# A change to a kernel

A Trainium2 kernel in raw Bass. Each change is traced through the code before it is run; then its result is given, and at the end why.

## The inputs

From the reference program:

~~~python
D_MODEL = 2048
BATCH = 1
SEQ = 256
DEPTH = 1
HEAD_DIM = 64
N_MIX_HEADS = D_MODEL // HEAD_DIM
A_HEADS = 3 * N_MIX_HEADS // 8
B_GROUPS = N_MIX_HEADS // 4
C_HEADS = N_MIX_HEADS - A_HEADS - B_GROUPS
A_WIDTH = A_HEADS * HEAD_DIM
B_WIDTH = B_GROUPS * HEAD_DIM
C_WIDTH = C_HEADS * HEAD_DIM
D_MIX = A_WIDTH + B_WIDTH + C_WIDTH
DILATED_PATTERNS = ((128, 1), (512, 4), (2048, 16))
BLOCK = 128
REL_BUCKETS = 32
REL_MAX_DISTANCE = 2048
CHUNK = 128
W_LORA = 64
A_LORA = 64
G_LORA = 256
C_LORA = W_LORA + A_LORA + G_LORA
C_IN_COLS = 3 * C_WIDTH + C_LORA
RWKV_GN_EPS = 64e-5
MEM_TOKENS = 256
MEM_HEADS = 4
MEM_HEAD_DIM = 128
MEM_INNER = MEM_HEADS * MEM_HEAD_DIM
D_FF = 5632
CONV_WIDTH = 3
IN_COLS = 3 * A_WIDTH + 2 * B_WIDTH + C_IN_COLS
NORM_EPS = 1e-6
NEG_INF = -1e30
DEPTH_2 = 2
HEAD_DIM_2 = 128
WINDOW = 128
RMS_EPS = 1e-6
NEG_INF_2 = -1e30
SWA_HEADS = 8
SWA_KV_HEADS = 2
SWA_WIDTH = SWA_HEADS * HEAD_DIM_2
SWA_KV_WIDTH = SWA_KV_HEADS * HEAD_DIM_2
def setup_inputs(seed=0):
    out = dict(first_inputs(seed))
    for name, value in second_inputs(seed + 1).items():
        if name != "x":
            out[name + "_2"] = value
    return out
def setup_inputs(seed=0):
    import zlib
    import numpy as np
    out = dict(_drawn_inputs(seed))
    spreads = {}
    factors = {'rwkv_a0': 3.366,
     'rwkv_k_k': 8.0,
     'rwkv_ln_bias': 8.0,
     'ffn_conv_b': 7.701,
     'norm_g_2': 8.0,
     'swa_sink_2': 8.0,
     'mla_q_norm_2': 8.0,
     'mla_w_uq_2': 3.237,
     'mla_kv_norm_2': 8.0,
     'diff_lambda_2': 2.766,
     'diff_subln_2': 8.0,
     'final_norm_2': 2.865}
    for name, (base, spread) in spreads.items():
        noise = np.random.default_rng([zlib.crc32(name.encode()), seed]).standard_normal(out[name].shape)
        drawn = base * np.exp(spread * noise) if base else spread * noise
        out[name] = jnp.asarray(drawn.astype(out[name].dtype))
    for name, factor in factors.items():
        out[name] = (out[name] * factor).astype(out[name].dtype)
    return out
~~~

## The kernel

This version passes the check below. Parts that the changes do not touch are left out, as marked.

~~~python
from contextlib import ExitStack
import math
import numpy as np
import concourse.bass as bass
from concourse import mybir
F32 = mybir.dt.float32
F32R = mybir.dt.float32r
I32 = mybir.dt.int32
ALU = mybir.AluOpType
ACT = mybir.ActivationFunctionType
AX = mybir.AxisListType
P = 128
# ... lines 13 to 16 left out
HD = 64
A_H, B_G, C_H = 12, 8, 12
A_W, B_W, C_W = A_H * HD, B_G * HD, C_H * HD
# ... lines 20 to 85 left out
def rounds(n):
    for _ in range(n):
        yield
def after(n, part):
    yield from rounds(n)
    yield from part
def spaced(part, pauses):
    for n in pauses:
        yield from rounds(n)
# ... lines 95 to 110 left out
def hybrid_two_blocks(nc, I, out):
    with ExitStack() as ctx:
# ... lines 113 to 235 left out
        class Group:
            def __init__(self, st, c, i=None):
# ... lines 238 to 241 left out
                self.first = st.unit(c)
                self.g = self.plus(2, c)
            def plus(self, by, k):
                return k if self.i is None else self.i * by + k
            def unit(self, k):
                return self.plus(2 * self.st.units, self.first + k)
            def slot_filled(self, j):
                return self.plus(8 * self.st.units, 16 * ((self.first + j) // 4 + 1))
            def number(self, k):
                return self.plus(2, self.st.G + self.c + k)
        def end_of(st):
            return Group(st, st.groups - 1)
        def load_units(sp, q, first=0, end=None):
            st = q.st
            for j in range(first, end or st.units):
                slot = (q.first + j) % 4
                if q.first + j >= 4:
# ... lines 259 to 268 left out
        def split_hi(act, q, j):
            st, slot = q.st, (q.first + j) % 4
            if st is ST_UP:
                act.wait_ge(right_landed[slot], q.plus(32, 16 * (q.c + 1)))
            act.wait_ge(landed[slot], q.slot_filled(j))
            if q.first + j >= 2:
                act.wait_ge(unit_used, q.unit(j - 1))
            act.activation(w_hi[:, slot % 2, :st.n], raw[:, slot, :st.n], ACT.Copy).then_inc(hi_made, 1)
        def split_lo(dve, q, j):
            st, slot = q.st, (q.first + j) % 4
# ... lines 279 to 287 left out
        def group_scalar(act, q, before=None, made=0):
# ... lines 289 to 299 left out
        def group_vector(dve, q, before=None, made=0, between=iter(())):
# ... lines 301 to 331 left out
        def products_scalar(act, st, before=None, made=0, more=False, opening=None, ahead=None, ends=True):
# ... lines 333 to 339 left out
        def products_vector(dve, st, before=None, made=0, more=False, opening=None, ahead=None, scale=iter(())):
# ... lines 341 to 355 left out
        def multiply(pe, q, j, row=None, ready=None):
            st, bank, slot = q.st, (2 * q.parity, 2 * q.parity + 1), (q.first + j) % 2
# ... lines 358 to 368 left out
            if st.tok:
                c0, n = st.tok
                at_once = bool(st.ch)
                for t in range(TB):
                    for k in range(st.kb):
                        kk = j * st.kb + k
                        o = PS[:, bank[1], t * n:(t + 1) * n] if at_once else PS[:, bank[t], :n]
                        hi, lo = st.left(kk) if st.left else (h_hi[:, kk, :], h_lo[:, kk, :])
                        last = three_pass(pe, o, hi[:, t * P:(t + 1) * P], lo[:, t * P:(t + 1) * P],
                                          wh[:, k, c0:c0 + n], wl[:, k, c0:c0 + n], kk == 0 and not (at_once and t),
                                          kk == end, at_once)
                    if t == 0 and st.early is not None and q.c == st.groups - 1 and j == st.units - 1:
                        last.then_inc(first_rows, 1)
            if st.wide is not None:
                c0, n = st.ch
                for c in range(n // P):
# ... lines 385 to 388 left out
                    cs = slice(c0 + c * P, c0 + (c + 1) * P)
                    sums = PS[:, q.bank + c, :].rearrange("p (a n) -> p a n", a=2)
                    for k in range(st.kb):
                        kk = j * st.kb + k
                        pe.matmul(sums, wh[:, k, cs], h_both[:, :, kk, :], start=kk == 0, stop=False, skip_group_check=True)
                    for k in range(st.kb):
                        kk = j * st.kb + k
                        last = pe.matmul(sums[:, 0, :], wl[:, k, cs], h_hi[:, kk, :], start=False, stop=kk == end,
                                         skip_group_check=True)
            elif st.ch:
                c0, n = st.ch
                for c in range(n // P):
                    for k in range(st.kb):
                        kk = j * st.kb + k
                        o = PS[:, bank[c // 2], (c % 2) * S:(c % 2 + 1) * S]
                        cs = slice(c0 + c * P, c0 + (c + 1) * P)
                        last = three_pass(pe, o, wh[:, k, cs], wl[:, k, cs], h_hi[:, kk, :], h_lo[:, kk, :],
                                          kk == 0 and c % 2 == 0, kk == end, True)
            last.then_inc(unit_used, 1)
        def multiply_highs_first(pe, q, hi_ready, lo_ready, turn):
            st, bank, slot = q.st, (2 * q.parity, 2 * q.parity + 1), q.first % 2
# ... lines 410 to 418 left out
            if st.tok:
                c0, n = st.tok
                rows = [(PS[:, bank[1], t * n:(t + 1) * n] if at_once else PS[:, bank[t], :n], slice(t * P, (t + 1) * P),
                         slice(c0, c0 + n), not (at_once and t)) for t in range(TB)]
            if st.ch:
                c0, n = st.ch
                for c in range(n // P):
                    cs = slice(c0 + c * P, c0 + (c + 1) * P)
# ... lines 427 to 431 left out
            for k in range(st.kb):
                hi_ready(k)
                for o, ts, ns, first in rows:
                    pe.matmul(o, h_hi[:, k, ts], wh[:, k, ns], start=k == 0 and first, stop=False, skip_group_check=True)
                    pe.matmul(o, h_hi[:, k, ts], wl[:, k, ns], start=False, stop=False, skip_group_check=True)
                for o, _, cs, first in blocks:
                    pe.matmul(o, wh[:, k, cs], h_hi[:, k, :], start=k == 0 and first, stop=False, skip_group_check=True)
# ... lines 439 to 493 left out
        def wide_sums(q, half, c0=0, n=4):
            return PS[:, q.bank + c0:q.bank + c0 + n, half * S:(half + 1) * S]
# ... lines 496 to 674 left out
        def quarters_add_job():
            j = Steps(norm_chain, dve="sum mean x0 x1 x2 x3", pool="rstd")
# ... lines 677 to 913 left out
        def prepare_tensor(pe):
            yield from rounds(4)
# ... lines 916 to 929 left out
        def prepare_scalar(act):
            yield from rounds(4)
# ... lines 932 to 963 left out
        sgu = Steps(Chain(new, "sgu"),
                    pe="w0 w1 mix0 mix1", act="w0c w1c gelu0 gelu1 sq nsq", pool="w0m w1m var nvar",
                    dve="mean0 mean1 mean c0 c1 sq1 varm n0 n1 add00 gate00 add01 gate01 add10 gate10 add11 gate11 nsq1 nms x0 x1")
# ... lines 967 to 973 left out
        def gating_tensor(pe):
# ... lines 975 to 986 left out
            yield from rounds(7)
# ... lines 988 to 1001 left out
        def gating_scalar(act):
# ... lines 1003 to 1013 left out
            yield from rounds(3)
            act.wait_ge(sgu.dve, sgu["c0"])
            norm_part_scalar(act, z_b[:, 0, B_W:], cat[:, 0, A_W:A_W + B_W], sgu_stats["ssq"]).then_inc(sgu.act, 1)
            yield from rounds(8)
# ... lines 1018 to 1020 left out
        def gating_vector(dve):
            st = sgu_stats
            yield from rounds(6)
# ... lines 1024 to 1034 left out
            dve.wait_ge(sgu.dve, sgu["c1"])
# ... lines 1036 to 1046 left out
            yield from rounds(3)
            for n in range(2):
                dve.wait_ge(sgu.pe, sgu[f"mix{n}"])
                c0, wide = A_W + 4 * n * HD, 4 * HD
                bias = ar(SBIAS, B_G)[:, 4 * n:4 * n + 4].unsqueeze(2).to_broadcast([P, 4, HD])
                for t_ in range(TB):
                    dve.tensor_tensor(cat[:, t_, c0:c0 + wide].rearrange("p (g n) -> p g n", g=4),
# ... lines 1054 to 1056 left out
                    dve.tensor_tensor(cat[:, t_, c0:c0 + wide], cat[:, t_, c0:c0 + wide],
# ... lines 1058 to 1086 left out
        MASKS, PAIR = 5632, 5632
        GUP, YT, LE = 4096, 6144, ((sp_, 6144), (rw, 7680))
        LNG, LNB = 0, C_W
        gup = rw(GUP, 2, C_W)
        yt = rw(YT, TB, C_W)
        level0_t = ar(MASKS + 7 * P, P)
        HEAD_TWO = LORA + C_W
        head_two, all_ones = rw(HEAD_TWO, 2), rw(HEAD_TWO + 2, P)
        pair_mask = rw(PAIR, 512).bitcast(I32)
        RATE = math.exp(-0.5)
        def level_mask(l):
            return ar(MASKS + P * l, P)
        def bc4(m):
            return m.unsqueeze(1).to_broadcast([P, 4, P])
        def lane_of(name, banks, mem, mats, rr, sa, s1, solve, le):
            at_, first = mem
            return dict(name=name, chain=Chain(new, name), banks=banks, mats=mats, kk=at_(first, S), a=at_(first + S, S),
                        bt=at_(first + 2 * S, S), R=rr[0](rr[1], 2, P), SA=sa[0](sa[1], 2, P), S1=s1[0](s1[1], P),
                        X=solve[0](solve[1], 4, P), XT=solve[0](solve[1] + 512, 4, P),
                        U=solve[0](solve[1] + 1024, 4, P), L=le[0](le[1], S), E=le[0](le[1] + S, S),
                        plus=col(2), minus=col(2), end=col(1), norm=col(2 * TB), mean=col(2 * TB), var=col(2 * TB))
        rk_lanes = [lane_of("rk0", (4, 5), (sd, 2048), sd(0, 4, 4, P), (sd, 2816), (sd, 3072), (sd, 3328), (sd, 3456),
                            LE[0]),
                    lane_of("rk1", (6, 7), (sd, 7040), sd(4992, 4, 4, P), (rw, 3584), (rw, 3840), (sd, 7808), (rw, 2048),
                            LE[1]),
                    lane_of("rk2", (0, 1), (sp_, 0), sp_(4096, 4, 4, P), (sp_, 768), (sp_, 1024), (ar, 5376), (sp_, 1280),
                            (sp_, 6656))]
        zeros = []
        two_early, ones_early = ar(22288, 2), z_v[:, 0, 384:512]
        early_rooms = [dict(kk=zc[:, 12 + 2 * n, :], a=zc[:, 13 + 2 * n, :], u0=at_[0], u1=at_[1], L=at_[2], E=at_[3])
                       for n, at_ in enumerate((
                           (ar(Z_QK + 2048, S), ar(Z_QK + 2048 + S, S), ar(Z_QK + 2048 + 2 * S, S), ar(Z_QK + 2048 + 3 * S, S)),
                           (cat[:, 0, 0:S], cat[:, 0, S:2 * S], cat[:, 0, 2 * S:3 * S], z_v[:, 1, 0:S]),
                           (cat[:, 1, 0:S], cat[:, 1, S:2 * S], cat[:, 1, 2 * S:3 * S], ar(Z_QK + 2048 + 3 * S, S))))]
        one_minus_ka, bonus = col(CB), col(2 * C_H)
        bonus3 = bonus.rearrange("p (t h) -> p t h", t=TB)
        rk_start = Steps(Chain(new, "rk_start"), dve="ka", pool="mask0 mask0_t")
        FIN_DVE, FIN_POOL = "fmean fmeans fcent fvar fvars fscale fgain fbonus fout", "fvb fvbb frstd"
        rk_jobs = {}
        for b in range(CB):
            lane = rk_lanes[b % 3]
            inside = b >= 3
            if b == 3:
                zeros += [Steps(lane_["chain"], pool="products diagonal state") for lane_ in rk_lanes]
            j = Steps(lane["chain"],
                      pe="low lora nsum nbc bonus0 bonus pair0 pair1 pair2 pair3 bt mt "
                         + " ".join((f"xt{l} " if l > 1 else "") + f"m{l} n{l}" for l in range(1, 7))
                         + " s0r s0m state s1r s1m out" + (" fgate" if inside else ""),
                      act="sig_e sig_a sq nb end f0 f1 g0 g1 h0 h1 hh btc " + " ".join(f"xc{l}" for l in range(2, 7))
                          + " r0 st0 st1 r1 y0 y1" + (" fsq" if inside else ""),
                      pool="npow" + (" " + FIN_POOL if inside else ""),
                      dve="l0 l1 kk ka kmod nmax kkn ru akk plus minus end0 end1 bon be kE rg al c0 c1 c2 c3 x0 xt0s "
                          + " ".join(f"u{l} x{l}s" for l in range(1, 7)) + " sa0 sa1" + (" " + FIN_DVE if inside else ""))
            j.lane, j.b, j.first, j.inside = lane, b, b < 3, inside
            U = lane["U"]
            j.room = early_rooms[b] if j.first else dict(
                kk=lane["kk"], a=lane["a"], L=lane["L"], E=lane["E"], u0=U[:, 0:2, :].rearrange("p i t -> p (i t)"),
                u1=U[:, 2:4, :].rearrange("p i t -> p (i t)"))
            j.bank = (6, 7, 5)[b] if j.first else lane["banks"][1]
            j.low = j.bank if j.first else lane["banks"][0]
            j.two, j.ones = (two_early, ones_early) if j.first else (head_two, all_ones)
            rk_jobs[b] = j
        def low_solved(j, l):
            return j[f"x{l - 1}s"] if l > 1 else j["xt0s"]
        def own(bank, c=0):
            return PS[:, bank, :].rearrange("p (q n) -> p q n", n=HD)[:, 4 * c:4 * c + 4:3, :]
        def two(ap):
            return ap.rearrange("p (h n) -> p h n", h=2)
        def block_views(j):
            lane, b = j.lane, j.b
            return lane, *lane["banks"], zc[:, b, :], zc[:, CB + b, :], slice(b * P, (b + 1) * P)
        def open_tensor(pe, j):
            u0, u1, B = j.room["u0"], j.room["u1"], j.bank
            if j.first:
                pe.wait_ge(lora_early, 64)
                pe.wait_ge(prep.act, prep["tanh"])
                if j.b == 2:
                    pe.wait_ge(sgu.act, sgu["w1c"])
                up, at = z_v[:, 0, :], j.b * P
            else:
                pe.wait_ge(lora_in, 48)
                pe.wait_ge(j.dve, j.dve0)
                pe.wait_ge(j.act, j.act0)
                up, at = raw_flat, LORA + j.b * P
            pe.matmul(PS[:, j.low, 0:S], up[0:HD, at:at + P], zc[0:HD, 18, :], start=True, stop=True).then_inc(j.pe, 1)
            if j.low == B:
                pe.wait_ge(j.pe, j["low"])
            pe.matmul(PS[:, B, S:2 * S], up[HD:P, at:at + P], zc[HD:P, 18, :], start=True, stop=True).then_inc(j.pe, 1)
            yield
            pe.wait_ge(j.act, j["sq"])
            pe.matmul(PS[:, B, 0:2], u0[:, 0:P], j.two, start=True, stop=True)
            pe.matmul(PS[:, B, 2:4], u0[:, P:2 * P], j.two, start=True, stop=True).then_inc(j.pe, 1)
            yield
            pe.wait_ge(j.act, j["nb"])
            pe.transpose(PS[:, B, 0:P], u1[:, 0:P], ident[:, :])
            pe.transpose(PS[:, B, P:2 * P], u1[:, P:2 * P], ident[:, :]).then_inc(j.pe, 1)
            yield
            pe.wait_ge(j.dve, j["ru"])
            for t_ in range(TB):
                pe.matmul(PS[:, B, S + 2 * t_:S + 2 * t_ + 2], u0[:, t_ * P:(t_ + 1) * P], j.two, start=True,
                          stop=True).then_inc(j.pe, 1)
            yield
        def open_scalar(act, j):
            (a, kk, u0, u1, L, E), B = (j.room[n] for n in ("a", "kk", "u0", "u1", "L", "E")), j.bank
            plus, minus, end, norm = (j.lane[n] for n in ("plus", "minus", "end", "norm"))
            act.wait_ge(j.pe, j["lora"])
            if j.first:
                act.wait_ge(prep.pe, prep[f"v{j.b}"])
                act.wait_ge(prep.dve, prep["m6"])
            act.activation(u0, PS[:, j.low, 0:S], ACT.Sigmoid, bias=par("w0", j.b)).then_inc(j.act, 1)
            act.activation(a, PS[:, B, S:2 * S], ACT.Sigmoid, bias=par("a0", j.b)).then_inc(j.act, 1)
            yield
            act.wait_ge(j.dve, j["kk"])
            act.activation(u0, kk, ACT.Square).then_inc(j.act, 1)
            yield
            act.wait_ge(j.pool, j["npow"])
            act.wait_ge(j.dve, j["kmod"])
# ... lines 1204 to 1206 left out
            act.wait_ge(j.dve, j["end1"])
# ... lines 1208 to 1210 left out
            elif j.b == 2:
                act.wait_ge(rk_jobs[0].dve, rk_jobs[0]["al"])
            for c in range(TB):
                cs = slice(c * P, (c + 1) * P)
                act.activation(E[:, cs], L[:, cs], ACT.Exp, scale=RATE, bias=minus[:, c:c + 1]).then_inc(j.act, 1)
            act.wait_ge(j.pe, j["nbc"])
            for c in range(TB):
                cs = slice(c * P, (c + 1) * P)
                act.activation(u1[:, cs], L[:, cs], ACT.Exp, scale=-RATE, bias=plus[:, c:c + 1]).then_inc(j.act, 1)
            yield
            act.wait_ge(j.pe, j["bonus"])
            for c in range(TB):
                act.activation(u0[:, c * P + 1:(c + 1) * P], L[:, c * P:(c + 1) * P - 1], ACT.Exp, scale=-RATE,
                               bias=plus[:, c:c + 1]).then_inc(j.act, 1)
            act.activation(u0.rearrange("p (c t) -> p c t", c=TB)[:, :, 0], plus, ACT.Exp).then_inc(j.act, 1)
            yield
        def open_vector(dve, j):
            (a, kk, u0, u1, L, E), B = (j.room[n] for n in ("a", "kk", "u0", "u1", "L", "E")), j.bank
            plus, minus, end, norm = (j.lane[n] for n in ("plus", "minus", "end", "norm"))
            r, k = zc[:, j.b, :], zc[:, CB + j.b, :]
            if j.first:
# ... lines 1232 to 1236 left out
            if j.first:
                dve.wait_ge(prep.pe, prep[f"v{j.b}"])
            dve.tensor_scalar(kk, k, par("k_k", j.b), None, ALU.mult).then_inc(j.dve, 1)
            yield
            dve.wait_ge(j.act, j["sig_a"])
            if j.first:
                dve.wait_ge(rk_start.dve, rk_start["ka"])
            dve.tensor_scalar(u1, a, par("k_a", j.b), one_minus_ka[:, j.b:j.b + 1], ALU.mult, ALU.add).then_inc(j.dve, 1)
            dve.wait_ge(j.dve, j["ka"])
# ... lines 1246 to 1251 left out
            dve.tensor_tensor(kk, kk, PS[:, B, 0:S], ALU.mult).then_inc(j.dve, 1)
            dve.scalar_tensor_tensor(out=u0, in0=r, scalar=par("r_k", j.b), in1=k, op0=ALU.mult, op1=ALU.mult)               .then_inc(j.dve, 1)
            dve.wait_ge(j.dve, j["kkn"])
            dve.tensor_tensor(a, a, kk, ALU.mult).then_inc(j.dve, 1)
            mid = L.rearrange("p (c t) -> p c t", c=TB)[:, :, 63]
            dve.tensor_scalar(plus, mid, RATE, None, ALU.mult).then_inc(j.dve, 1)
            dve.tensor_scalar(minus, mid, -RATE, None, ALU.mult).then_inc(j.dve, 1)
            dve.wait_ge(j.dve, j["plus"])
            dve.tensor_scalar(end, L[:, P - 1:P], -RATE, plus[:, 0:1], ALU.mult, ALU.add).then_inc(j.dve, 1)
            dve.wait_ge(j.dve, j["end0"])
            dve.tensor_tensor(end, end, minus[:, 1:2], ALU.add).then_inc(j.dve, 1)
# ... lines 1263 to 1271 left out
            dve.tensor_tensor(kk, kk, u0, ALU.mult).then_inc(j.dve, 1)
# ... lines 1273 to 1275 left out
        def qk_scalar(act, q):
            if q.c == 2:
                act.wait_ge(rk_jobs[0].dve, rk_jobs[0]["al"])
            qk_to_scalar(act, q)
        def qk_vector(dve, q):
            if q.c == 2:
                dve.wait_ge(rk_jobs[2].dve, rk_jobs[2]["al"])
            qk_to_vector(dve, q)
        def v0_scalar(act, q):
            act.wait_ge(rk_jobs[2].pe, rk_jobs[2]["lora"])
            act.wait_ge(rk_jobs[2].dve, rk_jobs[2]["l1"])
            v0_to_scalar(act, q)
        def v0_vector(dve, q):
            dve.wait_ge(rk_jobs[1].dve, rk_jobs[1]["al"])
# ... lines 1290 to 1293 left out
        def opened(part, e, pauses):
            return together(*[after(n, spaced(part(e, rk_jobs[b]), pauses)) for b, n in enumerate(EARLY)])
# ... lines 1296 to 1300 left out
            return opened(open_vector, dve, (3, 0, 1, 2, 2))
        def recur_tensor(pe, j):
            lane, A, B, r, k, bs = block_views(j)
            mats, X, XT, U, bt = (lane[n] for n in ("mats", "X", "XT", "U", "bt"))
            R, SA, S1, a, kk = lane["R"], lane["SA"], lane["S1"], j.room["a"], j.room["kk"]
            zero = zeros[rk_lanes.index(lane)]
            psA = PS[:, A, :].rearrange("p (i t) -> p i t", i=4)
            psB = PS[:, B, :].rearrange("p (i t) -> p i t", i=4)
            if j.first:
                pe.wait_ge(act_evac, ST_V0.G1)
                pe.wait_ge(dve_evac, ST_V0.G1)
                pe.wait_ge(sgu.act, sgu["nsq"])
                pe.wait_ge(sgu.dve, sgu["x1"])
                for b in range(3):
                    pe.wait_ge(rk_jobs[b].dve, rk_jobs[b]["bon"])
            else:
                yield from spaced(open_tensor(pe, j), (0, 0, 1, 0))
                yield
            pe.wait_ge(j.dve, j["al"])
            for c in range(2):
                cs = slice(c * P, c * P + P)
                if c:
                    pe.wait_ge(j.dve, j["c1"])
                for n, (left, right) in enumerate(((a, kk), (a, r), (k, kk), (k, r))):
                    for h in range(2):
                        rows = slice(HD * h, HD * h + HD)
                        last = pe.matmul(PS[:, (A, B)[h], n * P:(n + 1) * P], left[rows, cs], right[rows, cs], start=True,
                                         stop=True)
                        if n == 3:
                            last.then_inc(j.pe, 1)
                yield
            pe.wait_ge(j.dve, j["c3"])
            pe.transpose(PS[:, B, 0:P], a[:, 0:P], ident[:, :])
            pe.transpose(PS[:, B, P:2 * P], k[:, 0:P], ident[:, :]).then_inc(j.pe, 1)
            for i in range(4):
                last = pe.transpose(PS[:, A, i * P:(i + 1) * P], mats[:, i, 0, :], ident[:, :])
            last.then_inc(j.pe, 1)
            yield
            for l in range(1, 7):
                pe.wait_ge(j.dve, low_solved(j, l))
                if l > 1:
                    for i in range(4):
                        last = pe.transpose(psB[:, i, :], X[:, i, :], ident[:, :])
                    last.then_inc(j.pe, 1)
                for i in range(4):
                    last = pe.matmul(psA[:, i, :], mats[:, i, 0, :], X[:, i, :], start=True, stop=True)
                last.then_inc(j.pe, 1)
                yield
                pe.wait_ge(j.dve, j[f"u{l}"])
                pe.wait_ge(j.act, j[f"xc{l}"] if l > 1 else j["btc"])
                for i in range(4):
                    if l < 6:
                        last = pe.matmul(psB[:, i, :], XT[:, i, :], U[:, i, :], start=True, stop=True)
                    else:
                        last = pe.matmul(psA[:, i, :], U[:, i, :], XT[:, i, :], start=True, stop=True)
                last.then_inc(j.pe, 1)
                yield
            for c in range(2):
                if c:
                    pe.wait_ge(j.act, j["st1"])
                else:
                    pe.wait_ge(prep.act, prep["vt2"])
                    pe.wait_ge(zero.pool, zero["state"])
                for h in range(2):
                    o = PS[:, B, h * P:(h + 1) * P]
                    last = pe.matmul(o, mats[:, 2 * c + h, 2, :], vt[:, c, bs], start=True, stop=c == 0)
                    if c:
                        last = pe.matmul(o, kk[:, P:2 * P], S1, start=False, stop=True)
                last.then_inc(j.pe, 1)
                pe.wait_ge(j.act, j[f"r{c}"])
                pe.wait_ge(j.dve, j["x6s"])
                for h in range(2):
                    last = pe.matmul(PS[:, A, h * P:(h + 1) * P], XT[:, 2 * c + h, :], R[:, c, :], start=True, stop=True)
                last.then_inc(j.pe, 1)
                yield
                if c == 0:
                    pe.wait_ge(j.dve, j["sa0"])
                    pe.matmul(PS[:, B, 0:P], bt[:, 0:P], SA[:, 0, :], start=True, stop=False)
                    pe.matmul(PS[:, B, 0:P], bt[:, P:2 * P], vt[:, 0, bs], start=False, stop=True).then_inc(j.pe, 1)
                    yield
            pe.wait_ge(j.dve, j["sa1"])
            for i in range(4):
                c, o = i // 2, PS[:, B, i * P:(i + 1) * P]
                pe.matmul(o, mats[:, i, 1, :], SA[:, c, :], start=True, stop=False)
                last = pe.matmul(o, mats[:, i, 3, :], vt[:, c, bs], start=False, stop=c == 0)
                if c:
                    last = pe.matmul(o, r[:, P:2 * P], S1, start=False, stop=True)
            last.then_inc(j.pe, 1)
            yield
        def recur_scalar(act, j):
            lane, A, B, r, k, bs = block_views(j)
            XT, bt, R, S1, end = (lane[n] for n in ("XT", "bt", "R", "S1", "end"))
            psB = PS[:, B, :].rearrange("p (i t) -> p i t", i=4)
            if not j.first:
                yield from spaced(open_scalar(act, j), (0, 0, 0, 1, 0))
            yield
            yield
            act.wait_ge(j.pe, j["bt"])
            act.activation(bt, PS[:, B, 0:2 * P], ACT.Copy).then_inc(j.act, 1)
            yield
            for l in range(1, 7):
                if l > 1:
                    act.wait_ge(j.pe, j[f"xt{l}"])
                    act.activation(XT, psB, ACT.Copy).then_inc(j.act, 1)
                yield
                yield
            for c in range(2):
                act.wait_ge(j.pe, j[f"s{c}r"])
                act.activation(two(R[:, c, :]), own(B), ACT.Copy, scale=-1.0).then_inc(j.act, 1)
                yield
                if c == 0:
                    act.wait_ge(j.pe, j["state"])
                    for h in range(2):
                        hs = slice(HD * h, HD * h + HD)
                        act.activation(S1[hs, hs], PS[hs, B, hs], ACT.Copy, scale=end[hs, :]).then_inc(j.act, 1)
                    yield
            act.wait_ge(j.pe, j["out"])
            for c in range(TB):
                act.activation(two(yt[:, c, bs]), own(B, c), ACT.Copy).then_inc(j.act, 1)
            yield
        def recur_vector(dve, j):
            lane, A, B, r, k, bs = block_views(j)
            mats, X, XT, U, SA = (lane[n] for n in ("mats", "X", "XT", "U", "SA"))
            zero = zeros[rk_lanes.index(lane)]
            psA = PS[:, A, :].rearrange("p (i t) -> p i t", i=4)
            psB = PS[:, B, :].rearrange("p (i t) -> p i t", i=4)
            if not j.first:
                opening = open_vector(dve, j)
                yield
                next(opening)
                yield
                next(opening)
                next(opening)
                yield
                yield
                next(opening)
                yield
                next(opening)
                yield
            if j.first:
                dve.wait_ge(zero.pool, zero["diagonal"])
                dve.wait_ge(masks_in, 32)
            for i in range(4):
                dve.wait_ge(j.pe, j[f"pair{i}"])
                dve.copy_predicated(mats[:, i, :, :].rearrange("p m t -> p (m t)"), pair_mask, PS[:, (A, B)[i % 2], :])\
                   .then_inc(j.dve, 1)
                if i % 2:
                    yield
            dve.wait_ge(j.pe, j["mt"])
            if j.first:
                dve.wait_ge(rk_start.pool, rk_start["mask0_t"])
            dve.tensor_tensor(X, psA, bc4(level_mask(0)), ALU.mult).then_inc(j.dve, 1)
            dve.tensor_tensor(XT, mats[:, :, 0, :], bc4(level0_t), ALU.mult).then_inc(j.dve, 1)
            yield
            for l in range(1, 7):
                yield
                dve.wait_ge(j.pe, j[f"m{l}"])
                dve.tensor_tensor(U, psA, bc4(level_mask(l)), ALU.mult).then_inc(j.dve, 1)
                yield
                dve.wait_ge(j.pe, j[f"n{l}"])
                if l < 6:
                    dve.tensor_tensor(X, X, psB, ALU.add).then_inc(j.dve, 1)
                else:
                    dve.tensor_tensor(XT, XT, psA, ALU.add).then_inc(j.dve, 1)
            for c in range(2):
                dve.wait_ge(j.pe, j[f"s{c}m"])
                dve.tensor_copy(two(SA[:, c, :]), own(A)).then_inc(j.dve, 1)
                yield
                if c == 0:
                    yield
            yield
        def norm_gpsimd(pool, j):
            pool.wait_ge(j.dve, j["nmax"])
            power_minus_half(pool, j.lane["norm"], 2 * TB).then_inc(j.pool, 1)
        def recur_gpsimd(pool, j):
            if not j.first:
                yield
                yield
                norm_gpsimd(pool, j)
                yield from rounds(4)
            yield from rounds(22)
        def by_head(ap):
            return ap.rearrange("p c (h n) -> p c h n", h=2)
        def over(c):
            return c.rearrange("p (c h) -> p c h", c=TB).unsqueeze(3).to_broadcast([P, TB, 2, HD])
        def seg(c):
            return c.rearrange("p (c h) -> p c h", c=TB)
        def rows2(m):
            return m.rearrange("p (c n) -> p c n", c=TB)
        def finish_tensor(pe, j, made, bank, at=0):
            bs = slice(made.b * P, (made.b + 1) * P)
            pe.wait_ge(g_up_in, 16)
            pe.wait_ge(made.act, made["y1"])
            if j is not made:
                pe.wait_ge(j.dve, j.dve0)
            for c in range(TB):
                for k_ in range(2):
                    last = pe.matmul(PS[:, bank, at + c * P:at + (c + 1) * P], zc[:, 19 + k_, c * P:(c + 1) * P], gup[:, k_, bs],
                                     start=k_ == 0, stop=k_ == 1)
            last.then_inc(j.pe, 1)
            yield
            yield
            yield
            yield
        def finish_scalar(act, j, made, sq):
            yt_b = yt[:, :, made.b * P:(made.b + 1) * P]
            yield
            act.wait_ge(j.dve, j["fcent"])
            act.activation(rows2(sq), yt_b, ACT.Square).then_inc(j.act, 1)
            yield
            yield
            yield
        def finish_vector(dve, j, made, bank, mean, var, sq, vb_, at0=0, gates_made=None):
            b = made.b
            bs = slice(b * P, (b + 1) * P)
            yb, out_ = yt[:, :, bs], cat[:, :, A_W + B_W + b * P:A_W + B_W + (b + 1) * P]
            y4 = by_head(yb)
            def wide(at):
                return ar(at + b * P, P).unsqueeze(1).to_broadcast([P, TB, P])
            dve.wait_ge(made.act, made["y1"])
            dve.tensor_reduce(seg(mean), y4, AX.X, ALU.add).then_inc(j.dve, 1)
            dve.wait_ge(j.dve, j["fmean"])
            dve.tensor_scalar(mean, mean, 1.0 / HD, None, ALU.mult).then_inc(j.dve, 1)
            dve.wait_ge(j.dve, j["fmeans"])
            dve.tensor_tensor(y4, y4, over(mean), ALU.subtract).then_inc(j.dve, 1)
            yield
            yield
            dve.wait_ge(j.act, j["fsq"])
            dve.tensor_reduce(seg(var), by_head(rows2(sq)), AX.X, ALU.add).then_inc(j.dve, 1)
            dve.wait_ge(j.dve, j["fvar"])
            dve.tensor_scalar(var, var, 1.0 / HD, GN_EPS, ALU.mult, ALU.add).then_inc(j.dve, 1)
# ... lines 1532 to 1538 left out
            dve.wait_ge(j.dve, j["fgain"])
            dve.tensor_tensor(yb, yb, rows2(vb_), ALU.add).then_inc(j.dve, 1)
            dve.wait_ge(j.pe, j["fgate"])
            if gates_made:
                dve.wait_ge(gates_made.pe, gates_made["fgate"])
            dve.wait_ge(j.dve, j["fbonus"])
            dve.tensor_tensor(out_, yb, PS[:, bank, at0:at0 + S].rearrange("p (c n) -> p c n", c=TB), ALU.mult).then_inc(j.dve, 1)
            yield
        def finish_gpsimd(pool, j, made, var, vb_):
            b = made.b
            v = vt[:, :, b * P:(b + 1) * P]
            pool.wait_ge(made.act, made["y1"])
            pool.wait_ge(made.dve, made["sa1"])
            if j is not made:
                pool.wait_ge(j.dve, j.dve0)
                pool.wait_ge(j.pe, j.pe0)
            pool.tensor_tensor(by_head(rows2(vb_)), by_head(v),
                               bonus3[:, :, 2 * b:2 * b + 2].unsqueeze(3).to_broadcast([P, TB, 2, HD]),
                               ALU.mult).then_inc(j.pool, 1)
            pool.wait_ge(ln_in, 32)
            pool.wait_ge(j.pool, j["fvb"])
            pool.tensor_tensor(rows2(vb_), rows2(vb_), ar(LNB + b * P, P).unsqueeze(1).to_broadcast([P, TB, P]),
                               ALU.add).then_inc(j.pool, 1)
            yield
            yield
            pool.wait_ge(j.dve, j["fvars"])
            power_minus_half(pool, var, 2 * TB).then_inc(j.pool, 1)
            yield
            yield
        head_lanes = [dict(chain=Chain(new, f"da{i}"), bank=2 + i, s=m(at, 384), p=m(at + 384, 384), nm=col(2), den=col(2),
                           mean=col(2 * TB), var=col(2 * TB))
                      for i, (m, at) in enumerate(((sp_, 3328), (ar, 21248)))]
        DILATED = ((0, P), (P, S))
        side_jobs = []
        for n in range(A_H):
            j = Steps(head_lanes[n % 2]["chain"], pe="scores turned mixed", act="exp0 exp1 copied",
                      dve="biased0 biased1 max0 max1 neg recip put0 put1")
            j.kind, j.h, j.lane = "head", n, head_lanes[n % 2]
            side_jobs.append(j)
        a_norm = Steps(head_lanes[1]["chain"], act="sq", pool="rstd", dve="sq1 mean x0 x1")
        a_norm.kind, a_norm.lane, a_norm.ssq, a_norm.rstd = "norm", head_lanes[1], col(2), col(2)
        finishes = []
        for b in range(3):
            lane = head_lanes[b % 2]
            j = Steps(lane["chain"], pe="fgate", act="fsq", dve=FIN_DVE, pool=FIN_POOL)
            j.kind, j.lane, j.made = "finish", lane, rk_jobs[b]
            finishes.append(j)
        class Pause:
            kind = "pause"
            def __init__(self, rounds):
                self.rounds = rounds
        HEADS_FIRST, TO_FIRST, TO_SECOND, HEAD_ROUNDS = 8, 7, 0, 5
        LANE_JOBS = [[Pause(TO_FIRST)] + side_jobs[0:HEADS_FIRST:2] + [Pause(TO_SECOND)] + side_jobs[HEADS_FIRST::2]
                     + [finishes[0], finishes[2]],
                     [Pause(TO_FIRST)] + side_jobs[1:HEADS_FIRST:2] + [Pause(TO_SECOND)] + side_jobs[HEADS_FIRST + 1::2]
                     + [a_norm, finishes[1]]]
        PUT_FIRST = (0, 1, HEADS_FIRST, HEADS_FIRST + 1)
        def dilated_tensor(pe, j):
            lane, h = j.lane, j.h
            rows = slice(HD * (h % 2), HD * (h % 2) + HD)
            bank, pt_, p_ = lane["bank"], lane["s"], lane["p"]
            blk, kblk = zqk[:, h // 2, :], zqk[:, 6 + h // 2, :]
            if h < 2:
                pe.wait_ge(prep.act, prep["vt2"])
                pe.wait_ge(act_evac, ST_V0.G1)
                pe.wait_ge(dve_evac, ST_V0.G1)
                pe.wait_ge(sgu.act, sgu["nsq"])
                pe.wait_ge(sgu.dve, sgu["x1"])
            else:
                pe.wait_ge(j.dve, j.dve0)
            for t_, (o, n) in enumerate(DILATED):
                last = pe.matmul(PS[:, bank, o:o + n], blk[rows, t_ * P:(t_ + 1) * P], kblk[rows, 0:n], start=True, stop=True)
            last.then_inc(j.pe, 1)
            yield
            yield
            pe.wait_ge(j.act, j["exp1"])
            for o in range(3):
                last = pe.transpose(PS[:, bank, o * P:(o + 1) * P], p_[:, o * P:(o + 1) * P], ident[:, :])
            last.then_inc(j.pe, 1)
            yield
            yield
            pe.wait_ge(j.act, j["copied"])
            vp = slice((h // 2) * P, (h // 2) * P + P)
            pe.matmul(PS[:, bank, 0:P], pt_[:, 0:P], z_v[:, 0, vp], start=True, stop=True)
            pe.matmul(PS[:, bank, P:2 * P], pt_[:, P:2 * P], z_v[:, 0, vp], start=True, stop=False)
            pe.matmul(PS[:, bank, P:2 * P], pt_[:, 2 * P:3 * P], z_v[:, 1, vp], start=False, stop=True).then_inc(j.pe, 1)
            yield
        def dilated_scalar(act, j):
            lane = j.lane
            bank, p_, nm, den = lane["bank"], lane["p"], lane["nm"], lane["den"]
            yield
            act.wait_ge(j.dve, j["neg"])
            for t_, (o, n) in enumerate(DILATED):
                act.activation(p_[:, o:o + n], lane["s"][:, o:o + n], ACT.Exp, bias=nm[:, t_:t_ + 1], scale=0.125,
                               accum_out=den[:, t_:t_ + 1]).then_inc(j.act, 1)
            yield
            yield
            act.wait_ge(j.pe, j["turned"])
            act.activation(lane["s"], PS[:, bank, 0:384], ACT.Copy).then_inc(j.act, 1)
            yield
            yield
        def dilated_vector(dve, j):
            lane, h = j.lane, j.h
# ... lines 1642 to 1662 left out
        def put_aside(dve, j):
# ... lines 1664 to 1667 left out
            if h < 2:
                for b in range(3):
                    dve.wait_ge(rk_jobs[b].dve, rk_jobs[b]["al"])
# ... lines 1671 to 1701 left out
        class Late:
            def __init__(self, b, bank, at, work):
                self.j, self.bank, self.at = rk_jobs[b], bank, at
# ... lines 1705 to 1718 left out
        def put_first_vector(dve):
            yield from rounds(TO_FIRST + HEAD_ROUNDS)
            for j in side_jobs[0:2]:
                put_aside(dve, j)
            yield from rounds((HEADS_FIRST // 2) * HEAD_ROUNDS + TO_SECOND)
            for j in side_jobs[HEADS_FIRST:HEADS_FIRST + 2]:
                put_aside(dve, j)
            yield
        def side_tensor(pe, j):
            if j.kind == "pause":
                yield from rounds(j.rounds)
# ... lines 1730 to 1735 left out
        def side_scalar(act, j):
            if j.kind == "pause":
                yield from rounds(j.rounds)
# ... lines 1739 to 1744 left out
        def side_vector(dve, j):
            if j.kind == "pause":
                yield from rounds(j.rounds)
# ... lines 1748 to 1754 left out
        def side_gpsimd(pool, j):
            if j.kind == "pause":
                yield from rounds(j.rounds)
# ... lines 1758 to 1967 left out
        def beside_products(part, e, layer):
            made = L2[layer]["local"]
            return together(*[one_by_one([rounds(n + 1)] + [part(e, j) for j in js]) for n, js in enumerate(made)])
# ... lines 1971 to 1996 left out
        def up_scalar(act, q):
            if q.c >= 2:
                act.wait_ge(gated_made, q.plus(2, q.c - 1))
            act.activation(rows_up[:, q.parity, :, :], wide_sums(q, 0), ACT.Copy).then_inc(act_evac, 1)
        up_scale = []
        def up_vector(dve, q):
# ... lines 2003 to 2007 left out
            dve.wait_ge(added, q.plus(2, q.c + 1))
# ... lines 2009 to 2016 left out
        def conv_vector(dve, q):
            dve.wait_ge(first_tap, q.plus(2, q.c + 1))
            for back in (1, 2):
                if back == 2:
                    dve.wait_ge(taps, q.plus(4, 2 * q.c + 1))
# ... lines 2022 to 2028 left out
        def gate_scalar(act, q):
            act.wait_ge(taps, q.plus(4, 2 * q.c + 2))
            act.activation(conv[:, q.parity, 0:2, :], conv[:, q.parity, 0:2, :], ACT.Gelu_apprx_tanh).then_inc(gelu_made, 1)
        def gate_vector(dve, q):
            dve.wait_ge(gelu_made, q.plus(2, q.c + 1))
# ... lines 2034 to 2261 left out
        for layer in range(LAYERS):
            L2.append(dict(
                gates=Steps(gate_chain, act="g0 g1 g2 exp", dve="m0 m1 sum lam subln"),
                ranks=Steps(rank_chain, pe="c0 c1 c2 d0 d1 q r0 r1 r2",
# ... lines 2266 to 2285 left out
        def local_gates_scalar(act, layer):
            g, st = L2[layer]["gates"], ST2[layer]["tok"]
            for n in range(2):
                yield from rounds(6 if n == 0 else 4)
# ... lines 2290 to 2311 left out
        def ranks_tensor(pe, layer):
# ... lines 2313 to 2315 left out
            for (c0, nb, gname, dst), n in zip(RANKS, "cd"):
                yield
                for k in range(nb):
# ... lines 2319 to 2321 left out
                    for t_ in range(TB):
                        last = pe.transpose(PS[:, turn_bank(b), t_ * P:(t_ + 1) * P],
                                            ztok[:, t_, c0 + k * P:c0 + (k + 1) * P], ident[:, :])
# ... lines 2325 to 2347 left out
        def ranks_scalar(act, layer):
# ... lines 2349 to 2351 left out
            for (c0, nb, gname, dst), n in zip(RANKS, "qk"):
# ... lines 2353 to 2358 left out
                act.activation(ar(QR, wd), ztok[:, 0, c0:c0 + wd], ACT.Square,
# ... lines 2360 to 2378 left out
        def ranks_vector(dve, layer):
            r = L2[layer]["ranks"]
            yield
            for (c0, nb, gname, dst), n in zip(RANKS, "qk"):
# ... lines 2383 to 2386 left out
                square_vector(dve, ztok[:, 1, c0:c0 + wd], ar(QR + 512, wd), ss).then_inc(r.dve, 1)
# ... lines 2388 to 2392 left out
                for t_ in range(TB):
                    part = ztok[:, t_, c0:c0 + wd]
# ... lines 2395 to 2437 left out
        def put_diff(dve, j, t_, ps, rden):
# ... lines 2439 to 2444 left out
            first = j.job["mate"]["steps"]
            dve.tensor_tensor(rden, rden, L2[layer]["neg_lam"], ALU.mult).then_inc(j.dve, 1)
            dve.wait_ge(j.dve, j[f"lam{t_}"])
            dve.wait_ge(first.dve, first[f"put{t_}"])
# ... lines 2449 to 2594 left out
        def mixed_tensor(pe, layer, j):
            yield from rounds(MIXED_ROUND)
# ... lines 2597 to 2604 left out
        def mixed_scalar(act, layer, j):
            yield from rounds(MIXED_ROUND + 1)
# ... lines 2607 to 2612 left out
            yield from rounds(MIXED_SPLIT)
# ... lines 2614 to 2616 left out
        def mixed_vector(dve, layer, j):
            yield from rounds(MIXED_ROUND + 1)
# ... lines 2619 to 2624 left out
            yield from rounds(MIXED_SPLIT)
# ... lines 2626 to 2779 left out
        def mixer(e, recur, side, first=iter(())):
            run(together(first, *[one_by_one([recur(e, rk_jobs[b]) for b in (i, i + 3)]) for i in range(3)],
# ... lines 2782 to 2982 left out
        def _(dve):
# ... lines 2984 to 2997 left out
            dve.tensor_scalar(one_minus_ka, params[:, PARAM_AT["k_a"]:PARAM_AT["k_a"] + CB], -1.0, 1.0, ALU.mult,
                              ALU.add).then_inc(rk_start.dve, 1)
# ... lines 3000 to 3073 left out
        def _(pool):
# ... lines 3075 to 3079 left out
            norm_gpsimd(pool, rk_jobs[0])
            norm_gpsimd(pool, rk_jobs[1])
            next(gating)
            norm_gpsimd(pool, rk_jobs[2])
            run(gating)
            for n, (lane, zero) in enumerate(zip(rk_lanes, zeros)):
                pool.wait_ge(unit_used, ST_V0.U1 - (2 if n == 0 else 1))
                pool.memset(lane["mats"], 0.0).then_inc(zero.pool, 1)
                pool.wait_ge(zero.pool, zero["products"])
                pool.tensor_scalar(lane["mats"][:, :, 0, :], bc4(ident[:, :]), -1.0, None, ALU.mult).then_inc(zero.pool, 1)
                if n == 0:
                    pool.wait_ge(masks_in, 32)
                    for mask in (level_mask(0), level0_t):
                        pool.tensor_tensor(mask, mask, ident[:, :], ALU.subtract).then_inc(rk_start.pool, 1)
# ... lines 3094 to 3121 left out
        def _(sp):
# ... lines 3123 to 3146 left out
            sp.wait_ge(rk_jobs[5].pe, rk_jobs[5]["bonus"])
            sp.wait_ge(rk_jobs[5].dve, rk_jobs[5]["l1"])
            load_units(sp, Group(ST_OUT, 0), 0, 1)
            sp.wait_ge(rk_jobs[4].pe, rk_jobs[4]["out"])
            load_units(sp, Group(ST_OUT, 0), 1, 2)
            sp.wait_ge(rk_jobs[5].pe, rk_jobs[5]["fgate"])
# ... lines 3153 to 3233 left out
~~~

## The check

Each version is built for the chip and then run in the instruction-level simulator with its race detector on. The run must end, and the outputs must be finite and agree with the reference within bounds. A version can fail by a data race, a semaphore race, a deadlock, NaN or inf, wrong values, a read of memory that it has not written, or a refusal by the build. The simulator fills memory that was never written with NaN and refuses most reads of bytes that still belong to an earlier tile.

## Change 1, to the kernel above

~~~diff
--- before.py
+++ after.py
@@ -1134,8 +1134,8 @@
                          + " s0r s0m state s1r s1m out" + (" fgate" if inside else ""),
                       act="sig_e sig_a sq nb end f0 f1 g0 g1 h0 h1 hh btc " + " ".join(f"xc{l}" for l in range(2, 7))
                           + " r0 st0 st1 r1 y0 y1" + (" fsq" if inside else ""),
-                      pool="npow" + (" " + FIN_POOL if inside else ""),
-                      dve="l0 l1 kk ka kmod nmax kkn ru akk plus minus end0 end1 bon be kE rg al c0 c1 c2 c3 x0 xt0s "
+                      pool="npow xt0s" + (" " + FIN_POOL if inside else ""),
+                      dve="l0 l1 kk ka kmod nmax kkn ru akk plus minus end0 end1 bon be kE rg al c0 c1 c2 c3 x0 "
                           + " ".join(f"u{l} x{l}s" for l in range(1, 7)) + " sa0 sa1" + (" " + FIN_DVE if inside else ""))
             j.lane, j.b, j.first, j.inside = lane, b, b < 3, inside
             U = lane["U"]
@@ -1147,7 +1147,7 @@
             j.two, j.ones = (two_early, ones_early) if j.first else (head_two, all_ones)
             rk_jobs[b] = j
         def low_solved(j, l):
-            return j[f"x{l - 1}s"] if l > 1 else j["xt0s"]
+            return j[f"x{l - 1}s"] if l > 1 else j["x0"]
         def own(bank, c=0):
             return PS[:, bank, :].rearrange("p (q n) -> p q n", n=HD)[:, 4 * c:4 * c + 4:3, :]
         def two(ap):
@@ -1348,6 +1348,8 @@
                 yield
                 pe.wait_ge(j.dve, j[f"u{l}"])
                 pe.wait_ge(j.act, j[f"xc{l}"] if l > 1 else j["btc"])
+                if l == 1:
+                    pe.wait_ge(j.pool, j["xt0s"])
                 for i in range(4):
                     if l < 6:
                         last = pe.matmul(psB[:, i, :], XT[:, i, :], U[:, i, :], start=True, stop=True)
@@ -1448,9 +1450,8 @@
                     yield
             dve.wait_ge(j.pe, j["mt"])
             if j.first:
-                dve.wait_ge(rk_start.pool, rk_start["mask0_t"])
+                dve.wait_ge(rk_start.pool, rk_start["mask0"])
             dve.tensor_tensor(X, psA, bc4(level_mask(0)), ALU.mult).then_inc(j.dve, 1)
-            dve.tensor_tensor(XT, mats[:, :, 0, :], bc4(level0_t), ALU.mult).then_inc(j.dve, 1)
             yield
             for l in range(1, 7):
                 yield
@@ -1473,12 +1474,20 @@
             pool.wait_ge(j.dve, j["nmax"])
             power_minus_half(pool, j.lane["norm"], 2 * TB).then_inc(j.pool, 1)
         def recur_gpsimd(pool, j):
+            lane = j.lane
             if not j.first:
                 yield
                 yield
                 norm_gpsimd(pool, j)
                 yield from rounds(4)
-            yield from rounds(22)
+            yield from rounds(2)
+            pool.wait_ge(j.dve, j["c3"])
+            if j.first:
+                pool.wait_ge(rk_start.pool, rk_start["mask0_t"])
+            else:
+                pool.wait_ge(rk_jobs[j.b - 3].pe, rk_jobs[j.b - 3]["s1m"])
+            pool.tensor_tensor(lane["XT"], lane["mats"][:, :, 0, :], bc4(level0_t), ALU.mult).then_inc(j.pool, 1)
+            yield from rounds(20)
         def by_head(ap):
             return ap.rearrange("p c (h n) -> p c h n", h=2)
         def over(c):
~~~

### Trace

1. The diff, hunk by hunk.
 - The `Steps` of each `rk_jobs` entry: `xt0s` leaves the dve list and joins the pool list, now `npow xt0s` (plus `FIN_POOL` for b >= 3). This renumbers the dve and pool semaphores of each lane chain.
 - `low_solved`: for l = 1 it returns `j["x0"]`.
 - `recur_tensor`: at l = 1 there is an extra wait on `j.pool` for `xt0s` before the XT·U matmuls into psB.
 - `recur_vector`: the first-job wait becomes `mask0`, and the DVE write of XT is removed.
 - `recur_gpsimd`: after two rounds it waits on `c3`, then on `mask0_t` or the `s1m` of job b-3. It then writes `lane["XT"]` from `mats[:, :, 0, :]` and `level0_t`, and does 20 more rounds instead of 22 in one run.

2. Operands of the moved instruction. XT is at sd 3968, rw 2560 and sp_ 1792 for the three lanes, each [128, 4, 128] in SBUF. `mats` and `level0_t` are SBUF too, so GpSimd touches no PSUM. `tensor_tensor` multiply is a GpSimd operation, and the pool program already runs a `tensor_tensor` subtract against `ident` on the masks. The operands are legal.

3. Does the pool read `mats` too early? DVE writes them in the four `copy_predicated` calls, which increment c0 to c3. The pool's `pool.wait_ge(j.dve, j["c3"])` covers all four. The pool's own memset and diagonal write precede them, because DVE waits on `zero["diagonal"]`.

4. Are the old contents of XT still in use? For first jobs, c3 follows `pair3`, and PE issued that only after `act_evac`, `dve_evac`, `sgu` and the `bon` waits. For jobs 3 to 5, XT's last reader on the lane is the `s1m` matmul, which is waited for by name. The ACT copies `xc2` to `xc6` and the DVE add `x6s` precede that matmul through `n6` and `x6s`.

5. Are XT's new readers and writers ordered? The n1 matmul waits on `j.pool` for `xt0s`. PE's `xt2` follows n1 in order, and ACT's `xc2` overwrites XT only after `xt2`. The m1 matmul reads `mats` and X alone, and `x0` covers X as well as DVE's read of psA. DVE no longer reads `level0_t`, so `mask0` is enough for X. Data ordering holds if the counts mean what their names say.

6. Do they? The counts come from the lane's `Chain`. Jobs that share a lane share `Steps(lane["chain"], ...)`, and `j.dve0` is the count left by earlier Steps. Numbering therefore follows the order in which Steps are declared. The increments must be issued in that same order on each engine.

7. Declaration order on a lane's pool semaphore. The loop makes jobs 0, 1, 2 first. At `if b == 3:` it adds `zeros += [Steps(lane_["chain"], pool="products diagonal state") ...]`, then makes job 3.
 - Before the change: npow = 1, products = 2, diagonal = 3, state = 4, then job b+3's npow = 5.
 - After the change: npow = 1, xt0s = 2, products = 3, diagonal = 4, state = 5, then job b+3's npow = 6 and xt0s = 7.

8. Issue order on the pool engine. The printed body does `norm_gpsimd(pool, rk_jobs[0])`, then those of jobs 1 and 2, giving each lane's semaphore the value 1. Next comes the `zeros` loop. For lane 0, `pool.memset(lane["mats"], 0.0).then_inc(zero.pool, 1)` brings it to 2. The next line is `pool.wait_ge(zero.pool, zero["products"])`, which now asks for 3.

9. Can anything raise that semaphore from 2 to 3? Pool semaphores of a lane are incremented by pool instructions: npow, the zero steps, xt0s, and the finish steps. Every remaining one stands behind this wait. The new XT multiply is in `recur_gpsimd`, whose own `c3` needs DVE past `dve.wait_ge(zero.pool, zero["diagonal"])`, a pool increment issued after the stuck wait. In the old numbering the same wait asked for 2, which the memset had just supplied. That explains why the passing version runs.

10. Could the numbering be lenient, with zeros counted apart? `zero.pool` is built from `lane_["chain"]`, the jobs' own chain. The old order, npow then products, matches declaration after jobs 0 to 2 exactly. The bodies of `Chain` and `Steps` are left out, but a restarted count would give state = 3 and job 3's npow = 1, making later waits meaningless in the passing code. Cumulative numbering is the reading that fits `j.dve0` and `j.pe0`.

11. Consequences for the others. DVE's first `copy_predicated` waits on `diagonal` = 4 while the lane stays at 2, so c0 never arrives. PE stops at job 0's `c1` wait before its second block's matmuls. ACT stops waiting for `bt`. No engine can move the recurrence on.

12. Remaining place: round alignment. Pool totals stay 22 and 28 rounds, and the multiply comes after DVE's pair rounds. No further cycle shows in the printed rounds; the left-out pool lines and side bodies decide the rest.

13. Weighing. The data hazards of the moved write close, through `c3`, `s1m` and the n1 wait. The numbering does not: `xt0s` takes a number ahead of `products`, yet is issued after it. The pool would wait for 3 with its lane semaphore at 2, on every schedule, before the recurrence starts. No race or wrong value is met before that. The forecast is a deadlock.

Verdict before the run: it deadlocks (chance of passing: 3 in 100).

### Result

The version deadlocked.

~~~text
DeadlockException: Deadlock detected!
simulate(): machine quiescent with 59 timeline(s) still parked — deadlock:
  core 0 I-11695: parked on SemWait { wait: SyncWait { sync_type: semaphore, id: 164, ant_name: Some("rk0_pe"), wait_mode: sem_ge_imm, wait_value: Some(11), wait_reg: None }, receive_overhead_ns: 8 }
  core 0 I-14087: parked on SemWait { wait: SyncWait { sync_type: semaphore, id: 167, ant_name: Some("rk0_pool"), wait_mode: sem_ge_imm, wait_value: Some(4), wait_reg: None }, receive_overhead_ns: 11 }
  core 0 I-16749: parked on SemWait { wait: SyncWait { sync_type: semaphore, id: 167, ant_name: Some("rk0_pool"), wait_mode: sem_ge_imm, wait_value: Some(3), wait_reg: None }, receive_overhead_ns: 35 }
[cut]
~~~

## Trying a fix

Steps 7 to 9 found it. In the cut message, `rk0_pool` at 3 is the pool's `products` wait, `rk0_pool` at 4 is `diagonal` and `rk0_pe` at 11 is `bt`. First jobs need `xt0s` numbered after `state`; extending `zeros` supplies that on all three lanes.

~~~diff
--- before.py
+++ after.py
@@ -1128,5 +1128,5 @@
             inside = b >= 3
             if b == 3:
-                zeros += [Steps(lane_["chain"], pool="products diagonal state") for lane_ in rk_lanes]
+                zeros += [Steps(lane_["chain"], pool="products diagonal state xt0s") for lane_ in rk_lanes]
             j = Steps(lane["chain"],
                       pe="low lora nsum nbc bonus0 bonus pair0 pair1 pair2 pair3 bt mt "
@@ -1135,5 +1135,5 @@
                       act="sig_e sig_a sq nb end f0 f1 g0 g1 h0 h1 hh btc " + " ".join(f"xc{l}" for l in range(2, 7))
                           + " r0 st0 st1 r1 y0 y1" + (" fsq" if inside else ""),
-                      pool="npow xt0s" + (" " + FIN_POOL if inside else ""),
+                      pool="npow" + (" xt0s " + FIN_POOL if inside else ""),
                       dve="l0 l1 kk ka kmod nmax kkn ru akk plus minus end0 end1 bon be kE rg al c0 c1 c2 c3 x0 "
                           + " ".join(f"u{l} x{l}s" for l in range(1, 7)) + " sa0 sa1" + (" " + FIN_DVE if inside else ""))
@@ -1350,5 +1350,5 @@
                 pe.wait_ge(j.act, j[f"xc{l}"] if l > 1 else j["btc"])
                 if l == 1:
-                    pe.wait_ge(j.pool, j["xt0s"])
+                    pe.wait_ge(j.pool, (zero if j.first else j)["xt0s"])
                 for i in range(4):
                     if l < 6:
~~~

Each lane now counts `npow` 1, `products` 2, `diagonal` 3, `state` 4, first `xt0s` 5, then the inside job's `npow` 6 and `xt0s` 7, which is the issue order on the pool. The n1 wait follows the same numbers. The remaining risks are a left-out use of `xt0s` and a cycle through the pool's round order, since its 22 rounds exceed the 19 of the other engines. The printed waits show no such cycle, so a pass is likely. Chance of passing: 85 in 100.

The patched version passed the check.

The pass confirms that the counts now follow the pool's issue order in this schedule; the patched version was not run on a chip. It cures the fault and keeps the multiply on the pool, giving up no overlap that the printed lines show. By the same rule a `Steps` on a chain of its own for each lane, just for `xt0s`, should also do; it was not tried. No hunk was tested alone. The forecast's doubt about other uses of `xt0s` concerned left-out lines.

## Why change 1 failed

The deciding rule is that a name's number is its place in its chain's declaration order, which must match, for each engine's semaphore, the order of the increments. It is inferred from how the printed code uses the names, since the bodies of `Chain` and `Steps` are left out, and is borne out by the message's values. Before the change, one `npow` ahead of the `zeros` steps matched the single `norm_gpsimd` call per lane that comes before the memset.

A chip would be harmed too (not run): the Trainium skill's page on debugging hangs lists an unsatisfiable set of semaphore waits as a kernel-level cause.

The trace in hindsight. The forecast was right. Steps 7 to 9 decided it, by setting declaration order against issue order. Step 10 rested on the left-out bodies of `Chain` and `Steps`. The printed values settle that doubt, since a separate count would make products 1 and diagonal 2. The failing run stopped before the multiply, so it left the data ordering of steps 3 to 5 and the rounds of step 12 untested. The patched version keeps the multiply on the pool with the same `c3` and `s1m` waits, and its pass agrees with those steps for the schedule that was run.

To carry over. When a step is moved to another engine whose semaphore numbers come from declaration order on a shared chain, list that engine's increments in issue order and compare them with the declared numbers, including steps declared between the jobs.
